# A change to a kernel

A Trainium2 kernel in Tile. Each change is traced through the code before it is run; then its result is given, and at the end why.

## The inputs

From the reference program:

~~~python
D_MODEL = 1024
BATCH = 1
SEQ = 128
DEPTH = 2
DEC_BATCH = 1
DEC_SEQ = 512
PAST_LEN = 128
GRID_W = 64
N_MIXERS = 2
N_A_LAYERS = (DEPTH + 1) // 2
N_B_LAYERS = DEPTH // 2
EXPAND = 2
E_WIDTH = EXPAND * D_MODEL
CHUNK_A = 128
G_A = 8
H_B = 8
D_K = 128
D_V = E_WIDTH // H_B
KW = H_B * D_K
VW = H_B * D_V
CONV_K = 5
CHUNK_B = 64
B_IN_WIDTH = 2 * KW + 2 * VW + 4 * H_B
DEEPNORM_ALPHA = (2.0 * DEPTH) ** 0.25
DEEPNORM_BETA = (8.0 * DEPTH) ** -0.25
LN_EPS = 1e-6
POS_BASE = 10000.0
kernel_name = "hybrid_gmlp_deltanet_diffusion_step"
_first_inputs = setup_inputs
_narrow_inputs = setup_inputs
~~~

The reference program's inputs, by name, type and shape:

~~~text
x_prompt: float32 [1, 128, 1024]
x_sample: float32 [1, 512, 1024]
state_delta: float32 [1, 1, 2, 8, 128, 256]
c: float32 [1, 1024]
c_ctx: float32 [1024]
w_ada: float32 [2, 1024, 3072]
b_ada: float32 [2, 3072]
ln_g: float32 [2, 1024]
ln_b: float32 [2, 1024]
a_w_in: float32 [1, 1024, 6144]
a_ln_g: float32 [1, 2048]
a_ln_b: float32 [1, 2048]
a_w_s: float32 [1, 8, 128, 128]
a_b_s: float32 [1, 8, 128]
a_w_out: float32 [1, 2048, 1024]
b_w_in: float32 [1, 1024, 6176]
b_conv_w: float32 [1, 5, 4096]
b_A_log: float32 [1, 2, 8]
b_dt_bias: float32 [1, 2, 8]
b_norm_g: float32 [1, 256]
b_w_out: float32 [1, 2048, 1024]
~~~

## The kernel

This version passes the check below. Parts that the changes do not touch are left out, as marked.

~~~python
import math
import concourse.bass as bass
import concourse.tile as tile
from concourse import mybir
F32 = mybir.dt.float32
F32R = mybir.dt.float32r
F16 = mybir.dt.float16
AF = mybir.ActivationFunctionType
ALU = mybir.AluOpType
PSUM = bass.MemoryType.PSUM
P = 128
D = 1024
E = 2048
KC = D // P
EC = E // P
NPR = 128
NSA = 512
NT = NPR + NSA
TT = NT // P
HALF = NT // 2
H = 8
DV = 256
CONV = 5
PADN = NT + 2
LN_EPS = 1e-6
ALPHA = (2.0 * 2) ** 0.25
GA = 0.7978845608028654
GB = 0.044715
LV = 7
NPP, NPT, NPS = 2, 4, 2
POOL_TAPS = 1
CUBIC = True
def f32(ap):
    return ap.bitcast(F32)
def two(ap):
    return ap.rearrange("p (a b) -> p a b", a=2)
def tok(c):
    s = 0 if c == 0 else 2 + c * P
    return slice(s, s + P)
class Stream:
    def __init__(self, k, pool, raws, his, lo_engines):
        self.k, self.pool, self.raws, self.his = k, pool, raws, his
        self.lo_engines = lo_engines
        self.items, self.raw, self.parts, self.size, self.at = [], [], [], [], 0
    def add(self, ap, split=True):
        self.items.append((ap, split))
    def take(self, n=1):
        k, nc = self.k, self.k.nc
        last = min(self.at + self.raws, len(self.items))
        while len(self.raw) < last:
            ap, split = self.items[len(self.raw)]
            size = 1
            for d in ap.shape[1:]:
                size *= d
            w = k.t(self.pool, [P, D], F32, "wraw", bufs=self.raws)
            dst = w[:, 0:size]
            if len(ap.shape) == 3:
                dst = dst.rearrange("p (a b) -> p a b", a=ap.shape[1])
            nc.sync.dma_start(dst, ap)
            self.raw.append(w)
            self.size.append(size)
            self.parts.append(None)
        last = min(self.at + self.his, len(self.raw))
        for i in range(self.at, last):
            if self.items[i][1] and self.parts[i] is None:
                hl = [k.t(self.pool, [P, D], F32R, x, bufs=self.his) for x in ("whi", "wlo")]
                eng = self.lo_engines[i % len(self.lo_engines)]
                m = self.size[i]
                k.split(hl[0][:, 0:m], hl[1][:, 0:m], self.raw[i][:, 0:m], eng)
                self.parts[i] = hl
        out = [self.parts[i] or self.raw[i] for i in range(self.at, self.at + n)]
        self.at += n
        return out[0] if n == 1 else out
class Trunk:
    def __init__(self, tc, a, o, dbg=None):
        self.tc, self.nc, self.a, self.o = tc, tc.nc, a, o
        self.dbg = dbg
        self.n = 0
    def name(self, s):
        self.n += 1
        return f"{s}_{self.n}"
    def t(self, pool, shape, dt, tag, bufs=None):
        kw = {} if bufs is None else {"bufs": bufs}
        return pool.tile(shape, dt, tag=tag, name=self.name(tag), **kw)
    def pool(self, name, bufs=1, **kw):
        return self.tc.tile_pool(name=name, bufs=bufs, reuse_waits="tile", **kw)
    def dram(self, shape, name):
        return self.tc.dram_tile(shape, F32, name=self.name(name))
    def split(self, hi, lo, src, e_lo=None):
        self.nc.scalar.copy(hi, src)
        (e_lo or self.nc.vector).tensor_tensor(lo, src, f32(hi), op=ALU.subtract)
    def mm3(self, out, l_hi, l_lo, r_hi, r_lo, start, stop):
        mm = self.nc.tensor.matmul
        mm(out, l_hi, r_hi, start=start, stop=False)
        mm(out, l_lo, r_hi, start=False, stop=False)
        mm(out, l_hi, r_lo, start=False, stop=stop)
    def transpose(self, out, src, ident):
        self.nc.tensor.transpose(out, src, ident)
    def rstd(self, sp, var, eps, n=1):
        nc = self.nc
        ve = self.t(sp, [P, n], F32, f"ve{n}")
        nc.vector.tensor_scalar(ve, var, eps, None, op0=ALU.add)
        r = self.t(sp, [P, n], F32, f"rs{n}")
        nc.gpsimd.tensor_tensor(r, ve, self.mhalf[:, 0:n], op=ALU.pow)
        return r
# ... lines 106 to 112 left out
        nc.scalar.activation(sq, sq, AF.Tanh, scale=GA)
# ... lines 114 to 116 left out
        load = nc.sync.dma_start
# ... lines 118 to 130 left out
        nc.scalar.activation(th, self.cT, AF.Tanh, scale=0.5)
# ... lines 132 to 141 left out
        self.ident = t(cp, [P, P], F32, "ident")
# ... lines 143 to 160 left out
        pt = self.t(pp, [P, 512], F32, "pmod")
# ... lines 162 to 169 left out
        pg = t(pp, [P, 512], F32, "pmod")
# ... lines 171 to 189 left out
        for c, sl in ((0, slice(0, NPR)), (1, slice(NPR, NT))):
# ... lines 191 to 285 left out
    def out_phase(self, layer, get_y, finish):
        nc, a, t, pool = self.nc, self.a, self.t, self.pool
        with (pool("o_pa", 5, space=PSUM) as ppa, pool("o_pt", 3, space=PSUM) as pp,
# ... lines 289 to 294 left out
            for hf in range(2):
# ... lines 296 to 303 left out
                def done(i):
# ... lines 305 to 308 left out
                    nc.vector.bn_stats(stats[:, i, hf, :], res)
                def get(kc):
                    hi = t(psy, [P, NT], F32R, "yhi")
                    lo = t(psy, [P, NT], F32R, "ylo")
                    get_y(kc, hi, lo)
                    return hi, lo
# ... lines 315 to 337 left out
    def load_residual(self, sp, layer, i, r):
# ... lines 339 to 345 left out
        else:
            nc.sync.dma_start(r, self.n1[i])
            nc.gpsimd.tensor_tensor(r, r, self.lnb[:, 0, :], op=ALU.mult)
            nc.gpsimd.tensor_tensor(r, r, self.lnb[:, 1, :], op=ALU.add)
    def ln_rows(self, pool, layer, tag):
        nc, t = self.nc, self.t
        r = t(pool, [P, 2, D], F32, tag)
        nc.sync.dma_start(r, self.a["ln"][layer : layer + 1].broadcast_to([P, 2, D]))
        return r
    def out_a(self, y):
        nc, a, t = self.nc, self.a, self.t
        def get_y(kc, hi, lo):
            self.split(hi, lo, y[:, kc, :])
        lnT = t(self.ca, [P, 2, KC], F32, "lnT")
# ... lines 360 to 366 left out
        def finish(i, n, pp, sp):
# ... lines 368 to 370 left out
            for q in range(2):
# ... lines 372 to 375 left out
                for j in range(4):
                    kc = 4 * q + j
                    nc.scalar.activation(h[:, kc, :], pt[:, j, :], AF.Identity, scale=gs[:, kc, c : c + 1],
                                         bias=bs[:, kc, c : c + 1])
            sl = slice(i * P, (i + 1) * P)
            self.split(self.hT_hi[:, :, sl], self.hT_lo[:, :, sl], h)
        self.out_phase(0, get_y, finish)
    def layer_b(self):
        self.ws.lo_engines = [self.nc.gpsimd]
        tc, nc, a, t, pool = self.tc, self.nc, self.a, self.t, self.pool
        self.y_d = [self.dram([P, NT], "yd") for _ in range(EC)]
        self.e_d = [self.dram([P, H, P], "ed") for _ in range(TT)]
        with (pool("b_pp", NPP, space=PSUM) as self.pp, pool("b_pt", NPT, space=PSUM) as self.pt,
              pool("b_ps", NPS, space=PSUM) as self.psS, pool("b_c") as bc):
            self.masks = t(bc, [P, 4, P], F32, "masks")
            nc.sync.dma_start(self.masks, a["masks"])
            self.wm = t(bc, [P, LV + 1, 2, P], F16, "wm")
            nc.sync.dma_start(self.wm, a["wm"])
            self.id16 = t(bc, [P, P], F16, "id16")
            nc.scalar.copy(self.id16, self.ident)
            self.convw = t(bc, [P, H, 4, CONV], F32, "convw")
            nc.sync.dma_start(self.convw, a["convw"])
            self.ngT = t(bc, [P, 2], F32, "ngT")
            nc.sync.dma_start(self.ngT, a["ngT"])
            nc.vector.tensor_scalar(self.ngT, self.ngT, 0.5, None, op0=ALU.mult)
            self.scal = t(bc, [P, 6, TT, H], F32, "scal")
            self.neg = t(bc, [P, 2, TT, H], F32, "neg")
            self.beta = t(bc, [P, TT, 2, H], F32, "beta")
            with pool("b_g", 1) as bg, pool("b_g2", 2) as bg2:
                self.gates_b(bg, bg2)
            with pool("b_1", 1) as self.b1, pool("b_2", 2) as self.b2, pool("b_3", 3) as self.b3:
                self.xp = [t(self.b1, [P, NT + 6], F32, f"xp{i}") for i in range(2)]
                for x in self.xp:
                    nc.gpsimd.memset(x, 0.0)
                self.nxp = 0
                nxt = self.head(0)
                for h in range(H):
                    kq_hi, kq_lo, kn, v, ssq = nxt
                    ch = self.chunks(h, kq_hi, kq_lo)
                    o = self.scan(h, kq_hi, kq_lo, kn, v, ch)
                    if h + 1 < H:
                        nxt = self.head(h + 1)
                    self.head_out(h, o, ssq)
    def gates_b(self, sp, sp2):
        nc, a, t = self.nc, self.a, self.t
        w = self.ws.take()
        w_hi, w_lo = (x[:, 0:256].rearrange("p (k n) -> p k n", k=KC) for x in w)
        abT = t(sp, [32, NT], F32, "abT")
        for n in range(2):
            ps = t(self.pp, [P, 512], F32, "pp")
# ... lines 426 to 436 left out
        shape = [P, TT, 2 * H]
# ... lines 438 to 445 left out
        nc.scalar.activation(e, ax, AF.Exp, scale=-1.0)
# ... lines 447 to 469 left out
        for q, (lhs, dr) in enumerate(((m[:, 2], 0), (m[:, 3], 1), (m[:, 0], 0), (m[:, 1], 1), (ones, 0), (ones, 1))):
# ... lines 471 to 493 left out
    def project(self, evac):
        nc, t = self.nc, self.t
        w_hi, w_lo = (x.rearrange("p (k n) -> p k n", k=KC) for x in self.ws.take())
        for n in range(2):
            ps = t(self.pp, [P, 512], F32, "pp")
            for kc in range(KC):
                sl = slice(n * HALF, (n + 1) * HALF)
                self.mm3(ps[:, 0:HALF], w_hi[:, kc, :], w_lo[:, kc, :], self.hT_hi[:, kc, sl],
                         self.hT_lo[:, kc, sl], kc == 0, kc == KC - 1)
            evac(n, ps)
    def conv_chunk(self, h, q):
        nc, t = self.nc, self.t
        xp = self.xp[self.nxp % 2]
        self.nxp += 1
        def evac(n, ps):
            if n == 0:
                nc.scalar.copy(xp[:, 2 : 2 + NPR], ps[:, 0:NPR])
                nc.scalar.copy(xp[:, 4 + NPR : 4 + HALF], ps[:, NPR:HALF])
            else:
                nc.scalar.copy(xp[:, 4 + HALF : 4 + NT], ps[:, 0:HALF])
        self.project(evac)
        acc = t(self.b2, [P, PADN], F32, "cacc")
        w = self.convw[:, h, q]
        nc.vector.tensor_scalar(acc, xp[:, 0:PADN], w[:, 0:1], None, op0=ALU.mult)
        if POOL_TAPS:
            tap = t(self.b1, [P, PADN], F32, "cth")
            nc.gpsimd.tensor_scalar(tap, xp[:, 4 : 4 + PADN], w[:, 4:5], 0.0, op0=ALU.mult, op1=ALU.add)
            nc.gpsimd.tensor_tensor(acc, acc, tap, op=ALU.add)
        for i in range(1, CONV - POOL_TAPS):
            nc.vector.scalar_tensor_tensor(acc, xp[:, i : i + PADN], w[:, i : i + 1], acc, op0=ALU.mult, op1=ALU.add)
        th = t(self.b1, [P, PADN], F32, "cth")
        nc.scalar.activation(th, acc, AF.Tanh, scale=0.5)
        nc.vector.scalar_tensor_tensor(acc, th, 1.0, acc, op0=ALU.add, op1=ALU.mult)
        return acc
    def sumsq(self, src, dst):
        junk = self.t(self.b1, [P, 256], mybir.dt.bfloat16, "junk")
        n = src.shape[-1]
        self.nc.scalar.activation(junk[:, 0:n], src, AF.Square, accum_out=dst)
    def head(self, h):
        nc, a, t = self.nc, self.a, self.t
        b1, b2, b3, pt = self.b1, self.b2, self.b3, self.pt
        kq_hi = t(b2, [P, TT, 2, P], F32R, "kqhi")
        kq_lo = t(b2, [P, TT, 2, P], F32R, "kqlo")
        ssk = t(b2, [P, TT], F32, "ssk")
        ssq = t(b2, [P, TT], F32, "ssq")
        s = self.conv_chunk(h, 0)
        p4 = t(pt, [P, 4, P], F32, "pt")
        p1 = t(pt, [P, 4, P], F32, "pt")
        at = lambda c: p1[:, 0, :] if c == 0 else p4[:, c - 1, :]
        for c in range(TT):
            self.transpose(at(c), s[:, tok(c)], self.ident)
        for c in range(TT):
            self.sumsq(at(c), ssk[:, c : c + 1])
        rk = self.rstd(b2, ssk, 4.0 * LN_EPS, TT)
        kn = t(b2, [P, TT, P], F32, "kn")
        for c in range(TT):
            nc.vector.tensor_scalar(kn[:, c, :], at(c), rk[:, c : c + 1], None, op0=ALU.mult)
        k4 = t(pt, [P, 4, P], F32, "pt")
        k1 = t(pt, [P, 4, P], F32, "pt")
        for c in range(TT):
            self.transpose(k1[:, 0, :] if c == 0 else k4[:, c - 1, :], kn[:, c, :], self.ident)
        self.split(kq_hi[:, 1:TT, 0, :], kq_lo[:, 1:TT, 0, :], k4)
        self.split(kq_hi[:, 0, 0, :], kq_lo[:, 0, 0, :], k1[:, 0, :])
        s = self.conv_chunk(h, 1)
        s4 = s[:, tok(1).start : tok(4).stop].rearrange("p (c n) -> p c n", c=4)
        self.split(kq_hi[:, 1:TT, 1, :], kq_lo[:, 1:TT, 1, :], s4, nc.gpsimd)
        self.split(kq_hi[:, 0, 1, :], kq_lo[:, 0, 1, :], s[:, tok(0)], nc.gpsimd)
        p4 = t(pt, [P, 4, P], F32, "pt")
        p1 = t(pt, [P, 4, P], F32, "pt")
        for c in range(TT):
            self.transpose(p1[:, 0, :] if c == 0 else p4[:, c - 1, :], s[:, tok(c)], self.ident)
        for c in range(TT):
            self.sumsq(p1[:, 0, :] if c == 0 else p4[:, c - 1, :], ssq[:, c : c + 1])
        v = [t(b1, [P, DV], F32, "v", bufs=8) for _ in range(TT)]
        for q in range(2):
            s = self.conv_chunk(h, 2 + q)
            p4 = t(pt, [P, 4, P], F32, "pt")
            p1 = t(pt, [P, 4, P], F32, "pt")
            for c in range(TT):
                self.transpose(p1[:, 0, :] if c == 0 else p4[:, c - 1, :], s[:, tok(c)], self.ident)
            for c in range(TT):
                nc.scalar.mul(v[c][:, q * P : (q + 1) * P], p1[:, 0, :] if c == 0 else p4[:, c - 1, :], 0.5)
        return kq_hi, kq_lo, kn, v, ssq
    def chunks(self, h, kq_hi, kq_lo):
        nc, a, t = self.nc, self.a, self.t
        b1, b2, b3, pt = self.b1, self.b2, self.b3, self.pt
        m = self.masks
        R = range(TT)
        res, ai, alo, T, U = [], [], [], [None] * TT, [None] * TT
        for c in R:
            ex = t(b3, [P, P], F32, "ex")
            nc.sync.dma_start(ex, self.e_d[c][:, h, :])
            pg = t(pt, [P, 2, P], F32, "pt")
            self.mm3(pg, kq_hi[:, c, 0, :], kq_lo[:, c, 0, :], kq_hi[:, c], kq_lo[:, c], True, True)
            ge = t(b2, [P, 2, P], F32, "ge_")
            nc.vector.tensor_tensor(ge, pg, ex[:, None, :].broadcast_to([P, 2, P]), op=ALU.mult)
            A = t(b2, [P, 2, P], F32, "A")
            for d in range(2):
                nc.vector.scalar_tensor_tensor(A[:, d], ge[:, 0], self.beta[:, c, d, h : h + 1], m[:, 1 - d],
                                               op0=ALU.mult, op1=ALU.mult)
            A16 = t(b1, [P, 2, P], F16, "A16", bufs=5)
            nc.vector.tensor_tensor(A16, A, self.ident[:, None, :].broadcast_to([P, 2, P]), op=ALU.add)
            L16 = t(b1, [P, 2, P], F16, "L16", bufs=5)
            nc.gpsimd.tensor_tensor(L16, A, A16, op=ALU.subtract)
            ai.append(A16)
            alo.append(L16)
            qlo = t(b1, [P, 2, P], F32R, "qlo", bufs=5)
            qhi = t(b1, [P, 2, P], F32R, "qhi", bufs=5)
            qf = t(b1, [P, 2, P], F32, "qf")
            nc.gpsimd.tensor_tensor(qf, ge[:, 1, None, :].broadcast_to([P, 2, P]), m[:, 2:4], op=ALU.mult)
            self.split(qhi, qlo, qf)
            res.append([None, None, qhi, qlo])
        tu = lambda: t(b1, [P, 2, 2, P], F16, "TU", bufs=7)
        for c in R:
            p = t(pt, [P, 2, P], F32, "pt")
            for d in range(2):
                nc.tensor.matmul(p[:, d], ai[c][:, d], self.id16, start=True, stop=True)
            x = tu()
            nc.vector.tensor_tensor(x[:, 0], p, self.wm[:, 0], op=ALU.mult)
            nc.gpsimd.tensor_tensor(x[:, 1], ai[c], self.wm[:, LV], op=ALU.mult)
            T[c], U[c] = x[:, 0], x[:, 1]
        for l in range(1, LV):
            Y = []
            for c in R:
                p = t(pt, [P, 2, P], F32, "pt")
                for d in range(2):
                    nc.tensor.matmul(p[:, d], ai[c][:, d], T[c][:, d], start=True, stop=True)
                y = t(b1, [P, 2, P], F16, "Y", bufs=5)
                nc.vector.tensor_tensor(y, p, self.wm[:, l], op=ALU.mult)
                Y.append(y)
            for c in R:
                p = t(pt, [P, 2, 2, P], F32, "pt")
                last = l == LV - 1
                for d in range(2):
                    if not last:
                        nc.tensor.matmul(p[:, 0, d], U[c][:, d], Y[c][:, d], start=True, stop=True)
                    nc.tensor.matmul(p[:, 1, d], Y[c][:, d], U[c][:, d], start=True, stop=True)
                x = tu()
                if last:
                    nc.scalar.copy(x[:, 1], p[:, 1])
                else:
                    nc.scalar.copy(x, p)
                T[c], U[c] = x[:, 0], x[:, 1]
        for c in R:
            p = t(pt, [P, 2, P], F32, "pt")
            for d in range(2):
                nc.tensor.matmul(p[:, d], U[c][:, d], self.id16, start=True, stop=True)
            nc.scalar.copy(T[c], p)
        for c in R:
            p = t(pt, [P, 2, P], F32, "pt")
            for d in range(2):
                nc.tensor.matmul(p[:, d], ai[c][:, d], T[c][:, d], start=True, stop=False)
                nc.tensor.matmul(p[:, d], alo[c][:, d], T[c][:, d], start=False, stop=False)
                nc.tensor.matmul(p[:, d], self.id16, T[c][:, d], start=False, stop=True)
            r = t(b1, [P, 2, P], F16, "R", bufs=4)
            nc.vector.tensor_tensor(r, self.ident[:, None, :].broadcast_to([P, 2, P]), p, op=ALU.subtract)
            p = t(pt, [P, 2, P], F32, "pt")
            for d in range(2):
                nc.tensor.matmul(p[:, d], r[:, d], U[c][:, d], start=True, stop=True)
            d1 = t(b1, [P, 2, P], F16, "d1", bufs=4)
            nc.scalar.copy(d1, p)
            p = t(pt, [P, 2, P], F32, "pt")
            for d in range(2):
                nc.tensor.matmul(p[:, d], r[:, d], U[c][:, d], start=True, stop=False)
                nc.tensor.matmul(p[:, d], r[:, d], d1[:, d], start=False, stop=True)
            u = t(b1, [P, 2, P], F32R, "Ur", bufs=5)
            nc.gpsimd.tensor_scalar(u, U[c], 1.0, 0.0, op0=ALU.mult, op1=ALU.add)
            dl = t(b1, [P, 2, P], F32R, "Dr", bufs=5)
            nc.scalar.copy(dl, p)
            res[c][0:2] = [u, dl]
        return res
    def scan(self, h, kq_hi, kq_lo, kn, v, ch):
        nc, a, t = self.nc, self.a, self.t
        b1, b2, b3, pt, psS = self.b1, self.b2, self.b3, self.pt, self.psS
        o = [t(b1, [P, DV], F32, "o", bufs=6) for _ in range(TT)]
        def parts(tag, bufs):
            return [t(b1, [P, DV], F32R, tag + x, bufs=bufs) for x in ("h", "l")]
        def state(d):
            s = t(b1, [P, DV], F32, "S", bufs=3)
            nc.sync.dma_start(s, a["state"][d, h])
            hl = parts("S", 3)
            self.split(*hl, s)
            return s, hl
        seen = [0] * TT
        def unit(c, d, S):
            u, dl, qhi, qlo = ch[c]
            more = c == 0 or c != (4 if d == 0 else 1)
            if more:
                kl = t(b1, [P, P], F32R, "kdlo", bufs=4)
                kh = t(b1, [P, P], F32R, "kdhi", bufs=4)
                kd = t(b2, [P, P], F32, "kd")
                nc.gpsimd.tensor_tensor(kd, kn[:, c, :], self.scal[:, 2 + d, c, h : h + 1].broadcast_to([P, P]),
                                        op=ALU.mult)
                self.split(kh, kl, kd, nc.gpsimd)
            if S is not None:
                s, (sh, sl) = S
                p = t(psS, [P, 2, DV], F32, "ps")
                for q in range(2):
                    self.mm3(p[:, q], kq_hi[:, c, q, :], kq_lo[:, c, q, :], sh, sl, True, True)
                rh, rl = parts("r", 3)
                rf = t(b2, [P, DV], F32, "rf")
                nc.vector.scalar_tensor_tensor(rf, p[:, 0], self.neg[:, d, c, h : h + 1], v[c],
                                               op0=ALU.mult, op1=ALU.add)
                self.split(rh, rl, rf)
                eg = self.scal[:, d, c, h : h + 1]
                if not seen[c]:
                    nc.scalar.activation(o[c], p[:, 1], AF.Copy, scale=eg)
                else:
                    nc.vector.scalar_tensor_tensor(o[c], p[:, 1], eg, o[c], op0=ALU.mult, op1=ALU.add)
            else:
                rh, rl = parts("r", 3)
                self.split(rh, rl, v[c])
            yield
            p = t(psS, [P, 2, DV], F32, "ps")
            self.mm3(p[:, 0], u[:, d], dl[:, d], rh, rl, True, True)
            vh, vl = parts("vn", 3)
            vf = t(b2, [P, DV], F32, "vf")
            nc.scalar.activation(vf, p[:, 0], AF.Copy, scale=self.beta[:, c, d, h : h + 1])
            self.split(vh, vl, vf)
            yield
            p2 = None
            if more:
                p2 = t(psS, [P, DV], F32, "ps")
                self.mm3(p2, kh, kl, vh, vl, True, True)
            self.mm3(p[:, 1], qhi[:, d], qlo[:, d], vh, vl, True, True)
            if c == 0 and d == 0:
                nc.scalar.copy(o[c], p[:, 1])
            else:
                nc.vector.tensor_tensor(o[c], o[c], p[:, 1], op=ALU.add)
            seen[c] += 1
            if p2 is not None:
                s2 = t(b1, [P, DV], F32, "S", bufs=3)
                if S is None:
                    nc.scalar.copy(s2, p2)
                    nc.sync.dma_start(self.o["new_state"][d, h], s2)
                else:
                    nc.vector.scalar_tensor_tensor(s2, S[0], self.scal[:, 4 + d, c, h : h + 1], p2,
                                                   op0=ALU.mult, op1=ALU.add)
                    hl = parts("S", 3)
                    self.split(*hl, s2)
                    nxt[d] = (s2, hl)
            yield
        nxt = [state(0), state(1)]
        for s in range(4):
            g = [unit(1 + s, 0, nxt[0]), unit(4 - s, 1, nxt[1])]
            for _ in range(3):
                for x in g:
                    next(x)
            if s == 1:
                g = [unit(0, 0, None), unit(0, 1, None)]
                for _ in range(3):
                    for x in g:
                        next(x)
        return o
    def head_out(self, h, o, ssq):
        nc, t = self.nc, self.t
        b1, b2, pt = self.b1, self.b2, self.pt
        sso = t(b2, [P, TT], F32, "sso")
        for c in range(TT):
            self.sumsq(o[c], sso[:, c : c + 1])
        qe = t(b2, [P, TT], F32, "qe")
        e = float(P) * LN_EPS
        nc.vector.tensor_scalar(qe, ssq, e, e * 4.0 * LN_EPS, op0=ALU.mult, op1=ALU.add)
        nc.vector.scalar_tensor_tensor(qe, sso, 1.0 / DV, qe, op0=ALU.mult, op1=ALU.add)
        f = self.rstd(b2, qe, 0.0, TT)
        for c in range(TT):
            nc.vector.tensor_scalar(o[c], o[c], f[:, c : c + 1], None, op0=ALU.mult)
        for q in range(2):
            z2 = t(b1, [P, NT], F32, "z2")
            def evac(n, ps):
                dst = z2[:, n * HALF : (n + 1) * HALF]
                nc.scalar.activation(dst, ps[:, 0:HALF], AF.Tanh, scale=0.5)
                nc.vector.scalar_tensor_tensor(dst, dst, 1.0, ps[:, 0:HALF], op0=ALU.add, op1=ALU.mult)
            self.project(evac)
            p4 = t(pt, [P, 4, P], F32, "pt")
            p1 = t(pt, [P, 4, P], F32, "pt")
            for c in range(TT):
                self.transpose(p1[:, 0, :] if c == 0 else p4[:, c - 1, :], o[c][:, q * P : (q + 1) * P], self.ident)
            ng = self.ngT[:, q : q + 1]
            for p, sl in ((p1[:, 0, :], slice(0, P)), (p4.rearrange("p c n -> p (c n)"), slice(P, NT))):
                nc.vector.scalar_tensor_tensor(z2[:, sl], p, ng, z2[:, sl], op0=ALU.mult, op1=ALU.mult)
            nc.sync.dma_start(self.y_d[2 * h + q], z2)
    def out_b(self):
        nc, a, t = self.nc, self.a, self.t
        def get_y(kc, hi, lo):
            y = t(self.pyf, [P, NT], F32, "yf")
            nc.sync.dma_start(y, self.y_d[kc])
            self.split(hi, lo, y)
        with self.pool("ob_c") as pc, self.pool("ob_y", 3) as self.pyf:
            self.lnb = self.ln_rows(pc, 0, "lnb0")
            ln1 = self.ln_rows(pc, 1, "lnb1")
            def finish(i, n, pp, sp):
                nc.gpsimd.tensor_tensor(n, n, ln1[:, 0, :], op=ALU.mult)
                nc.vector.tensor_tensor(n, n, ln1[:, 1, :], op=ALU.add)
                dst = self.o["y_prompt"] if i == 0 else self.o["y_sample"][(i - 1) * P : i * P, :]
                nc.sync.dma_start(dst, n)
            self.out_phase(1, get_y, finish)
    def stream(self):
        s, a = self.ws, self.a
        def ada(layer, blk):
            for i in range(2):
                s.add(a["w_ada"][layer, blk, i], split=False)
        for kc in range(KC):
            ada(0, kc)
            if kc % 2 == 0:
                s.add(a["w_v"][0, :, kc : kc + 2, :])
        for blk in range(1, 4):
            for kc in range(0, KC, 2):
                s.add(a["w_v"][blk, :, kc : kc + 2, :])
        adas = [(0, KC + b) for b in range(4)] + [(1, b) for b in range(KC + 4)]
        for c in range(EC):
            for i in range(2):
                s.add(a["w_uz"][c, i])
            ada(*adas[c])
        for hf in range(2):
            for kc in range(0, EC, 2):
                s.add(a["a_wo"][hf, :, kc : kc + 2, :])
        s.add(a["w_ab"])
        for h in range(H + 1):
            if h < H:
                for q in range(4):
                    s.add(a["w_b"][h, q])
            if h > 0:
                for q in range(4, 6):
                    s.add(a["w_b"][h - 1, q])
        for hf in range(2):
            for kc in range(0, EC, 2):
                s.add(a["b_wo"][hf, :, kc : kc + 2, :])
    def run(self):
        nc, t, pool = self.nc, self.t, self.pool
        with pool("const") as self.cp, pool("w") as pw, pool("hT") as ph:
            self.ws = Stream(self, pw, 3, 2, [nc.vector, nc.vector, nc.gpsimd])
            self.stream()
            self.hT_hi = t(ph, [P, KC, NT], F32R, "hThi")
            self.hT_lo = t(ph, [P, KC, NT], F32R, "hTlo")
            with pool("a_y") as py, pool("a_k") as self.ca:
                self.constants(self.ca, self.cp)
                y = self.layer_a(py)
                self.out_a(y)
            if self.dbg == "h":
                nc.sync.dma_start(self.o["dbg"][0], f32(self.hT_hi))
                nc.sync.dma_start(self.o["dbg"][1], f32(self.hT_lo))
                return
            self.layer_b()
            self.out_b()
def trunk(tc, a, o, dbg=None):
    Trunk(tc, a, o, dbg).run()
# ... lines 841 to 846 left out
def layout(i):
# ... lines 848 to 856 left out
    a["pos"] = c_(np.concatenate([np.repeat(er, 64, axis=0), np.tile(ec, (8, 1))], axis=1))
# ... lines 858 to 895 left out
    wm = []
# ... lines 897 to 900 left out
        wm.append(np.stack([m, m.T], axis=1))
# ... lines 902 to 904 left out
_OUTS = [("y_prompt", (NPR, D)), ("y_sample", (NSA, D)), ("new_state", (2, H, P, DV))]
def kernel(**inputs):
# ... lines 907 to 911 left out
    for name, v in layout({k: np.asarray(v) for k, v in inputs.items()}).items():
        arrays[f"in_{name}"] = v
        a[name] = nc.dram_tensor(f"in_{name}", v.shape, mybir.dt.from_np(v.dtype), kind="ExternalInput").ap()
    for name, shape in _OUTS:
        o[name] = nc.dram_tensor(f"out_{name}", shape, F32, kind="ExternalOutput").ap()
# ... lines 917 to 922 left out
~~~

## The check

Each version is built for the chip and then run in the instruction-level simulator with its race detector on. The run must end, and the outputs must be finite and agree with the reference within bounds. A version can fail by a data race, a semaphore race, a deadlock, NaN or inf, wrong values, a read of memory that it has not written, or a refusal by the build. The simulator fills memory that was never written with NaN and refuses most reads of bytes that still belong to an earlier tile. Tile gives a tile its slot at its first write; tiles of one tag take their slots in the order in which the code first writes them, while other ready work may be reordered; a deadlock over slots is found when the kernel is built. The race detector takes semaphore waits and drains, with what follows from them, as order. Queue order serves between TensorE's matmuls and transposes, except in the row-tile case below; on another engine it does not order a compute instruction's write after an earlier compute instruction's read, whatever the distance. It also counts as data races, when nothing orders them, two engines on one PSUM bank and 32-partition quadrant, reads included; two matmuls from different row tiles of one tiling mode into one bank and quadrant; and two Pool instructions in which different Q7 cores both read or both write the same 16 partitions, the cores being counted from each operand's start partition. A wait on an engine's compute instruction covers its earlier compute instructions. Most reads of SBUF or PSUM bytes last written under another tensor's name are refused, padding included.

## Change 1, to the kernel above

~~~diff
--- before.py
+++ after.py
@@ -27,8 +27,11 @@
 GA = 0.7978845608028654
 GB = 0.044715
 LV = 7
-NPP, NPT, NPS = 2, 4, 2
-POOL_TAPS = 1
+NPP, NPT, NPX, NPS = 2, 3, 1, 2
+POOL_TAPS = 0
+ZLAG = 1
+RAWS = 2
+KQB, TUB, U16B, OB = 15, 6, 10, 10
 CUBIC = True
 def f32(ap):
     return ap.bitcast(F32)
@@ -37,6 +40,13 @@
 def tok(c):
     s = 0 if c == 0 else 2 + c * P
     return slice(s, s + P)
+def windows():
+    for w in range(-2, H + ZLAG):
+        yield [(f, w + d, n) for f, d, n in (("scan", 0, 15), ("chunks", 1, 41), ("head", 2, 9), ("head_out", -ZLAG, 6))
+               if 0 <= w + d < H]
+def turns(parts):
+    return [(i, k) for _, i, k in sorted(((k + 0.5) / n, i, k) for i, (_, _, n) in enumerate(parts) for k in range(n))]
+PROJECTS = {"head": {0: 0, 2: 1, 4: 2, 6: 3}, "head_out": {1: 4, 3: 5}}
 class Stream:
     def __init__(self, k, pool, raws, his, lo_engines):
         self.k, self.pool, self.raws, self.his = k, pool, raws, his
@@ -381,12 +391,13 @@
             self.split(self.hT_hi[:, :, sl], self.hT_lo[:, :, sl], h)
         self.out_phase(0, get_y, finish)
     def layer_b(self):
-        self.ws.lo_engines = [self.nc.gpsimd]
         tc, nc, a, t, pool = self.tc, self.nc, self.a, self.t, self.pool
+        self.ws.lo_engines = [nc.gpsimd]
         self.y_d = [self.dram([P, NT], "yd") for _ in range(EC)]
         self.e_d = [self.dram([P, H, P], "ed") for _ in range(TT)]
+        self.kv_d = [self.dram([P, TT, P + DV], "kvd") for _ in range(H)]
         with (pool("b_pp", NPP, space=PSUM) as self.pp, pool("b_pt", NPT, space=PSUM) as self.pt,
-              pool("b_ps", NPS, space=PSUM) as self.psS, pool("b_c") as bc):
+              pool("b_px", NPX, space=PSUM) as self.px, pool("b_ps", NPS, space=PSUM) as self.psS, pool("b_c") as bc):
             self.masks = t(bc, [P, 4, P], F32, "masks")
             nc.sync.dma_start(self.masks, a["masks"])
             self.wm = t(bc, [P, LV + 1, 2, P], F16, "wm")
@@ -403,19 +414,18 @@
             self.beta = t(bc, [P, TT, 2, H], F32, "beta")
             with pool("b_g", 1) as bg, pool("b_g2", 2) as bg2:
                 self.gates_b(bg, bg2)
-            with pool("b_1", 1) as self.b1, pool("b_2", 2) as self.b2, pool("b_3", 3) as self.b3:
+            with pool("b_1", 1) as self.b1, pool("b_2", 2) as self.b2:
                 self.xp = [t(self.b1, [P, NT + 6], F32, f"xp{i}") for i in range(2)]
                 for x in self.xp:
                     nc.gpsimd.memset(x, 0.0)
                 self.nxp = 0
-                nxt = self.head(0)
-                for h in range(H):
-                    kq_hi, kq_lo, kn, v, ssq = nxt
-                    ch = self.chunks(h, kq_hi, kq_lo)
-                    o = self.scan(h, kq_hi, kq_lo, kn, v, ch)
-                    if h + 1 < H:
-                        nxt = self.head(h + 1)
-                    self.head_out(h, o, ssq)
+                self.kq, self.ch, self.oo, self.ssq = {}, {}, {}, {}
+                for parts in windows():
+                    gens = [getattr(self, f)(h) for f, h, n in parts]
+                    for i, k in turns(parts):
+                        next(gens[i], None)
+                    for g in gens:
+                        assert next(g, None) is None
     def gates_b(self, sp, sp2):
         nc, a, t = self.nc, self.a, self.t
         w = self.ws.take()
@@ -529,171 +539,192 @@
         junk = self.t(self.b1, [P, 256], mybir.dt.bfloat16, "junk")
         n = src.shape[-1]
         self.nc.scalar.activation(junk[:, 0:n], src, AF.Square, accum_out=dst)
+    def flip(self, src, use):
+        for c0, n in ((1, TT - 1), (0, 1)):
+            p = self.t(self.px, [P, 4, P], F32, "px")
+            for c in range(n):
+                self.transpose(p[:, c, :], src(c0 + c), self.ident)
+            use(c0, p[:, 0:n, :])
     def head(self, h):
         nc, a, t = self.nc, self.a, self.t
-        b1, b2, b3, pt = self.b1, self.b2, self.b3, self.pt
-        kq_hi = t(b2, [P, TT, 2, P], F32R, "kqhi")
-        kq_lo = t(b2, [P, TT, 2, P], F32R, "kqlo")
+        b1, b2 = self.b1, self.b2
+        kq = self.kq[h] = [[t(b1, [P, 2, P], F32R, x, bufs=KQB) for x in ("kqh", "kql")] for _ in range(TT)]
         ssk = t(b2, [P, TT], F32, "ssk")
-        ssq = t(b2, [P, TT], F32, "ssq")
+        ssq = self.ssq[h] = t(b1, [P, TT], F32, "ssq", bufs=4)
         s = self.conv_chunk(h, 0)
-        p4 = t(pt, [P, 4, P], F32, "pt")
-        p1 = t(pt, [P, 4, P], F32, "pt")
-        at = lambda c: p1[:, 0, :] if c == 0 else p4[:, c - 1, :]
+        yield
+        kn = t(b1, [P, TT, P], F32, "kn")
+        def unit_rows(c0, p):
+            n = p.shape[1]
+            for c in range(n):
+                self.sumsq(p[:, c, :], ssk[:, c0 + c : c0 + c + 1])
+            rk = self.rstd(b2, ssk[:, c0 : c0 + n], 4.0 * LN_EPS, n)
+            for c in range(n):
+                nc.vector.tensor_scalar(kn[:, c0 + c, :], p[:, c, :], rk[:, c : c + 1], None, op0=ALU.mult)
+        def back(c0, p):
+            for c in range(p.shape[1]):
+                hi, lo = kq[c0 + c]
+                nc.scalar.copy(hi[:, 0, :], p[:, c, :])
+                nc.vector.tensor_tensor(lo[:, 0, :], p[:, c, :], f32(hi)[:, 0, :], op=ALU.subtract)
+        self.flip(lambda c: s[:, tok(c)], unit_rows)
+        nc.sync.dma_start(self.kv_d[h][:, :, 0:P], kn)
+        self.flip(lambda c: kn[:, c, :], back)
+        yield
+        s = self.conv_chunk(h, 1)
+        yield
         for c in range(TT):
-            self.transpose(at(c), s[:, tok(c)], self.ident)
-        for c in range(TT):
-            self.sumsq(at(c), ssk[:, c : c + 1])
-        rk = self.rstd(b2, ssk, 4.0 * LN_EPS, TT)
-        kn = t(b2, [P, TT, P], F32, "kn")
-        for c in range(TT):
-            nc.vector.tensor_scalar(kn[:, c, :], at(c), rk[:, c : c + 1], None, op0=ALU.mult)
-        k4 = t(pt, [P, 4, P], F32, "pt")
-        k1 = t(pt, [P, 4, P], F32, "pt")
-        for c in range(TT):
-            self.transpose(k1[:, 0, :] if c == 0 else k4[:, c - 1, :], kn[:, c, :], self.ident)
-        self.split(kq_hi[:, 1:TT, 0, :], kq_lo[:, 1:TT, 0, :], k4)
-        self.split(kq_hi[:, 0, 0, :], kq_lo[:, 0, 0, :], k1[:, 0, :])
-        s = self.conv_chunk(h, 1)
-        s4 = s[:, tok(1).start : tok(4).stop].rearrange("p (c n) -> p c n", c=4)
-        self.split(kq_hi[:, 1:TT, 1, :], kq_lo[:, 1:TT, 1, :], s4, nc.gpsimd)
-        self.split(kq_hi[:, 0, 1, :], kq_lo[:, 0, 1, :], s[:, tok(0)], nc.gpsimd)
-        p4 = t(pt, [P, 4, P], F32, "pt")
-        p1 = t(pt, [P, 4, P], F32, "pt")
-        for c in range(TT):
-            self.transpose(p1[:, 0, :] if c == 0 else p4[:, c - 1, :], s[:, tok(c)], self.ident)
-        for c in range(TT):
-            self.sumsq(p1[:, 0, :] if c == 0 else p4[:, c - 1, :], ssq[:, c : c + 1])
-        v = [t(b1, [P, DV], F32, "v", bufs=8) for _ in range(TT)]
+            self.split(kq[c][0][:, 1, :], kq[c][1][:, 1, :], s[:, tok(c)], nc.gpsimd)
+        def squares(c0, p):
+            for c in range(p.shape[1]):
+                self.sumsq(p[:, c, :], ssq[:, c0 + c : c0 + c + 1])
+        self.flip(lambda c: s[:, tok(c)], squares)
+        yield
         for q in range(2):
             s = self.conv_chunk(h, 2 + q)
-            p4 = t(pt, [P, 4, P], F32, "pt")
-            p1 = t(pt, [P, 4, P], F32, "pt")
-            for c in range(TT):
-                self.transpose(p1[:, 0, :] if c == 0 else p4[:, c - 1, :], s[:, tok(c)], self.ident)
-            for c in range(TT):
-                nc.scalar.mul(v[c][:, q * P : (q + 1) * P], p1[:, 0, :] if c == 0 else p4[:, c - 1, :], 0.5)
-        return kq_hi, kq_lo, kn, v, ssq
-    def chunks(self, h, kq_hi, kq_lo):
+            yield
+            v = t(b1, [P, TT, P], F32, "v")
+            def scale(c0, p):
+                nc.scalar.mul(v[:, c0 : c0 + p.shape[1], :], p, 0.5)
+            self.flip(lambda c: s[:, tok(c)], scale)
+            nc.sync.dma_start(self.kv_d[h][:, :, P * (1 + q) : P * (2 + q)], v)
+            yield
+    def chunks(self, h):
         nc, a, t = self.nc, self.a, self.t
-        b1, b2, b3, pt = self.b1, self.b2, self.b3, self.pt
+        b1, b2, pt = self.b1, self.b2, self.pt
         m = self.masks
+        kq = self.kq[h]
         R = range(TT)
-        res, ai, alo, T, U = [], [], [], [None] * TT, [None] * TT
+        pe, ai, alo, T, U = [], [], [], [None] * TT, [None] * TT
+        half = lambda: t(pt, [P, 2, P], F32, "pt")
+        tu = lambda: t(b1, [P, 2, 2, P], F16, "TU", bufs=TUB)
         for c in R:
-            ex = t(b3, [P, P], F32, "ex")
+            ex = t(b2, [P, P], F32, "ex")
             nc.sync.dma_start(ex, self.e_d[c][:, h, :])
-            pg = t(pt, [P, 2, P], F32, "pt")
-            self.mm3(pg, kq_hi[:, c, 0, :], kq_lo[:, c, 0, :], kq_hi[:, c], kq_lo[:, c], True, True)
-            ge = t(b2, [P, 2, P], F32, "ge_")
-            nc.vector.tensor_tensor(ge, pg, ex[:, None, :].broadcast_to([P, 2, P]), op=ALU.mult)
-            A = t(b2, [P, 2, P], F32, "A")
+            pg = half()
+            hi, lo = kq[c]
+            self.mm3(pg, hi[:, 0, :], lo[:, 0, :], hi, lo, True, True)
+            g = t(b2, [P, P], F32, "ge")
+            nc.vector.tensor_tensor(g, pg[:, 0], ex, op=ALU.mult)
+            x = t(b1, [P, P], F32, "pe", bufs=10)
+            nc.vector.tensor_tensor(x, pg[:, 1], ex, op=ALU.mult)
+            pe.append(x)
+            A = t(b1, [P, 2, P], F32, "A")
             for d in range(2):
-                nc.vector.scalar_tensor_tensor(A[:, d], ge[:, 0], self.beta[:, c, d, h : h + 1], m[:, 1 - d],
+                nc.vector.scalar_tensor_tensor(A[:, d], g, self.beta[:, c, d, h : h + 1], m[:, 1 - d],
                                                op0=ALU.mult, op1=ALU.mult)
             A16 = t(b1, [P, 2, P], F16, "A16", bufs=5)
-            nc.vector.tensor_tensor(A16, A, self.ident[:, None, :].broadcast_to([P, 2, P]), op=ALU.add)
+            nc.gpsimd.tensor_tensor(A16, A, self.ident[:, None, :].broadcast_to([P, 2, P]), op=ALU.add)
             L16 = t(b1, [P, 2, P], F16, "L16", bufs=5)
             nc.gpsimd.tensor_tensor(L16, A, A16, op=ALU.subtract)
             ai.append(A16)
             alo.append(L16)
-            qlo = t(b1, [P, 2, P], F32R, "qlo", bufs=5)
-            qhi = t(b1, [P, 2, P], F32R, "qhi", bufs=5)
-            qf = t(b1, [P, 2, P], F32, "qf")
-            nc.gpsimd.tensor_tensor(qf, ge[:, 1, None, :].broadcast_to([P, 2, P]), m[:, 2:4], op=ALU.mult)
-            self.split(qhi, qlo, qf)
-            res.append([None, None, qhi, qlo])
-        tu = lambda: t(b1, [P, 2, 2, P], F16, "TU", bufs=7)
-        for c in R:
-            p = t(pt, [P, 2, P], F32, "pt")
+            p = half()
             for d in range(2):
-                nc.tensor.matmul(p[:, d], ai[c][:, d], self.id16, start=True, stop=True)
+                nc.tensor.matmul(p[:, d], A16[:, d], self.id16, start=True, stop=True)
             x = tu()
             nc.vector.tensor_tensor(x[:, 0], p, self.wm[:, 0], op=ALU.mult)
-            nc.gpsimd.tensor_tensor(x[:, 1], ai[c], self.wm[:, LV], op=ALU.mult)
+            nc.gpsimd.tensor_tensor(x[:, 1], A16, self.wm[:, LV], op=ALU.mult)
             T[c], U[c] = x[:, 0], x[:, 1]
+            yield
+        def level_y(l, c):
+            p = half()
+            for d in range(2):
+                nc.tensor.matmul(p[:, d], ai[c][:, d], T[c][:, d], start=True, stop=True)
+            y = t(b1, [P, 2, P], F16, "Y", bufs=4)
+            nc.vector.tensor_tensor(y, p, self.wm[:, l], op=ALU.mult)
+            return y
+        def level_tu(l, c, y):
+            last = l == LV - 1
+            p = t(pt, [P, 2, 2, P], F32, "pt")
+            for d in range(2):
+                if not last:
+                    nc.tensor.matmul(p[:, 0, d], U[c][:, d], y[:, d], start=True, stop=True)
+                nc.tensor.matmul(p[:, 1, d], y[:, d], U[c][:, d], start=True, stop=True)
+            if last:
+                x = t(b1, [P, 2, P], F16, "U16", bufs=U16B)
+                nc.scalar.copy(x, p[:, 1])
+                U[c] = x
+            else:
+                x = tu()
+                nc.scalar.copy(x, p)
+                T[c], U[c] = x[:, 0], x[:, 1]
         for l in range(1, LV):
-            Y = []
-            for c in R:
-                p = t(pt, [P, 2, P], F32, "pt")
-                for d in range(2):
-                    nc.tensor.matmul(p[:, d], ai[c][:, d], T[c][:, d], start=True, stop=True)
-                y = t(b1, [P, 2, P], F16, "Y", bufs=5)
-                nc.vector.tensor_tensor(y, p, self.wm[:, l], op=ALU.mult)
-                Y.append(y)
-            for c in R:
-                p = t(pt, [P, 2, 2, P], F32, "pt")
-                last = l == LV - 1
-                for d in range(2):
-                    if not last:
-                        nc.tensor.matmul(p[:, 0, d], U[c][:, d], Y[c][:, d], start=True, stop=True)
-                    nc.tensor.matmul(p[:, 1, d], Y[c][:, d], U[c][:, d], start=True, stop=True)
-                x = tu()
-                if last:
-                    nc.scalar.copy(x[:, 1], p[:, 1])
-                else:
-                    nc.scalar.copy(x, p)
-                T[c], U[c] = x[:, 0], x[:, 1]
+            Y = [None] * TT
+            for c in range(TT + 1):
+                if c < TT:
+                    Y[c] = level_y(l, c)
+                if c > 0:
+                    level_tu(l, c - 1, Y[c - 1])
+                    yield
         for c in R:
-            p = t(pt, [P, 2, P], F32, "pt")
+            p = half()
             for d in range(2):
                 nc.tensor.matmul(p[:, d], U[c][:, d], self.id16, start=True, stop=True)
+            T[c] = t(b1, [P, 2, P], F16, "T16", bufs=2)
             nc.scalar.copy(T[c], p)
-        for c in R:
-            p = t(pt, [P, 2, P], F32, "pt")
+            p = half()
             for d in range(2):
                 nc.tensor.matmul(p[:, d], ai[c][:, d], T[c][:, d], start=True, stop=False)
                 nc.tensor.matmul(p[:, d], alo[c][:, d], T[c][:, d], start=False, stop=False)
                 nc.tensor.matmul(p[:, d], self.id16, T[c][:, d], start=False, stop=True)
-            r = t(b1, [P, 2, P], F16, "R", bufs=4)
+            r = t(b1, [P, 2, P], F16, "R", bufs=2)
             nc.vector.tensor_tensor(r, self.ident[:, None, :].broadcast_to([P, 2, P]), p, op=ALU.subtract)
-            p = t(pt, [P, 2, P], F32, "pt")
+            p = half()
             for d in range(2):
                 nc.tensor.matmul(p[:, d], r[:, d], U[c][:, d], start=True, stop=True)
-            d1 = t(b1, [P, 2, P], F16, "d1", bufs=4)
+            d1 = t(b1, [P, 2, P], F16, "d1", bufs=2)
             nc.scalar.copy(d1, p)
-            p = t(pt, [P, 2, P], F32, "pt")
+            p = half()
             for d in range(2):
                 nc.tensor.matmul(p[:, d], r[:, d], U[c][:, d], start=True, stop=False)
                 nc.tensor.matmul(p[:, d], r[:, d], d1[:, d], start=False, stop=True)
-            u = t(b1, [P, 2, P], F32R, "Ur", bufs=5)
-            nc.gpsimd.tensor_scalar(u, U[c], 1.0, 0.0, op0=ALU.mult, op1=ALU.add)
-            dl = t(b1, [P, 2, P], F32R, "Dr", bufs=5)
+            dl = t(b1, [P, 2, P], F16, "D16", bufs=U16B)
             nc.scalar.copy(dl, p)
-            res[c][0:2] = [u, dl]
-        return res
-    def scan(self, h, kq_hi, kq_lo, kn, v, ch):
+            self.ch.setdefault(h, []).append((U[c], dl, pe[c]))
+            yield
+    def scan(self, h):
         nc, a, t = self.nc, self.a, self.t
-        b1, b2, b3, pt, psS = self.b1, self.b2, self.b3, self.pt, self.psS
-        o = [t(b1, [P, DV], F32, "o", bufs=6) for _ in range(TT)]
-        def parts(tag, bufs):
-            return [t(b1, [P, DV], F32R, tag + x, bufs=bufs) for x in ("h", "l")]
+        b1, b2, psS = self.b1, self.b2, self.psS
+        kq, ch = self.kq[h], self.ch[h]
+        o = self.oo[h] = [t(b1, [P, DV], F32, "o", bufs=OB) for _ in range(TT)]
+        def parts(tag, bufs, n=DV):
+            return [t(b1, [P, n], F32R, tag + x, bufs=bufs) for x in ("h", "l")]
         def state(d):
             s = t(b1, [P, DV], F32, "S", bufs=3)
             nc.sync.dma_start(s, a["state"][d, h])
             hl = parts("S", 3)
             self.split(*hl, s)
             return s, hl
+        def load(c):
+            kv = t(b1, [P, P + DV], F32, "kv", bufs=4)
+            nc.sync.dma_start(kv, self.kv_d[h][:, c, :])
+            return kv
         seen = [0] * TT
-        def unit(c, d, S):
-            u, dl, qhi, qlo = ch[c]
+        def unit(c, d, S, kv):
+            U, dl, pe = ch[c]
             more = c == 0 or c != (4 if d == 0 else 1)
             if more:
-                kl = t(b1, [P, P], F32R, "kdlo", bufs=4)
-                kh = t(b1, [P, P], F32R, "kdhi", bufs=4)
-                kd = t(b2, [P, P], F32, "kd")
-                nc.gpsimd.tensor_tensor(kd, kn[:, c, :], self.scal[:, 2 + d, c, h : h + 1].broadcast_to([P, P]),
-                                        op=ALU.mult)
+                kd = t(b1, [P, P], F32, "kd")
+                nc.gpsimd.tensor_scalar(kd, kv[:, 0:P], self.scal[:, 2 + d, c, h : h + 1], 0.0,
+                                        op0=ALU.mult, op1=ALU.add)
+                kh, kl = parts("kd", 3, P)
                 self.split(kh, kl, kd, nc.gpsimd)
+            ur, dr = parts("u", 3, P)
+            nc.gpsimd.tensor_scalar(ur, U[:, d], 1.0, 0.0, op0=ALU.mult, op1=ALU.add)
+            nc.gpsimd.tensor_scalar(dr, dl[:, d], 1.0, 0.0, op0=ALU.mult, op1=ALU.add)
+            qf = t(b1, [P, P], F32, "qf")
+            nc.gpsimd.tensor_tensor(qf, pe, self.masks[:, 2 + d], op=ALU.mult)
+            qhi, qlo = parts("q", 3, P)
+            self.split(qhi, qlo, qf, nc.gpsimd)
+            v = kv[:, P : P + DV]
             if S is not None:
                 s, (sh, sl) = S
                 p = t(psS, [P, 2, DV], F32, "ps")
                 for q in range(2):
-                    self.mm3(p[:, q], kq_hi[:, c, q, :], kq_lo[:, c, q, :], sh, sl, True, True)
-                rh, rl = parts("r", 3)
-                rf = t(b2, [P, DV], F32, "rf")
-                nc.vector.scalar_tensor_tensor(rf, p[:, 0], self.neg[:, d, c, h : h + 1], v[c],
-                                               op0=ALU.mult, op1=ALU.add)
+                    self.mm3(p[:, q], kq[c][0][:, q, :], kq[c][1][:, q, :], sh, sl, True, True)
+                rh, rl = parts("r", 2)
+                rf = t(b1, [P, DV], F32, "rf")
+                nc.vector.scalar_tensor_tensor(rf, p[:, 0], self.neg[:, d, c, h : h + 1], v, op0=ALU.mult, op1=ALU.add)
                 self.split(rh, rl, rf)
                 eg = self.scal[:, d, c, h : h + 1]
                 if not seen[c]:
@@ -701,13 +732,13 @@
                 else:
                     nc.vector.scalar_tensor_tensor(o[c], p[:, 1], eg, o[c], op0=ALU.mult, op1=ALU.add)
             else:
-                rh, rl = parts("r", 3)
-                self.split(rh, rl, v[c])
+                rh, rl = parts("r", 2)
+                self.split(rh, rl, v)
             yield
             p = t(psS, [P, 2, DV], F32, "ps")
-            self.mm3(p[:, 0], u[:, d], dl[:, d], rh, rl, True, True)
-            vh, vl = parts("vn", 3)
-            vf = t(b2, [P, DV], F32, "vf")
+            self.mm3(p[:, 0], ur, dr, rh, rl, True, True)
+            vh, vl = parts("vn", 2)
+            vf = t(b1, [P, DV], F32, "vf")
             nc.scalar.activation(vf, p[:, 0], AF.Copy, scale=self.beta[:, c, d, h : h + 1])
             self.split(vh, vl, vf)
             yield
@@ -715,7 +746,7 @@
             if more:
                 p2 = t(psS, [P, DV], F32, "ps")
                 self.mm3(p2, kh, kl, vh, vl, True, True)
-            self.mm3(p[:, 1], qhi[:, d], qlo[:, d], vh, vl, True, True)
+            self.mm3(p[:, 1], qhi, qlo, vh, vl, True, True)
             if c == 0 and d == 0:
                 nc.scalar.copy(o[c], p[:, 1])
             else:
@@ -735,19 +766,22 @@
             yield
         nxt = [state(0), state(1)]
         for s in range(4):
-            g = [unit(1 + s, 0, nxt[0]), unit(4 - s, 1, nxt[1])]
+            g = [unit(1 + s, 0, nxt[0], load(1 + s)), unit(4 - s, 1, nxt[1], load(4 - s))]
             for _ in range(3):
                 for x in g:
                     next(x)
+                yield
             if s == 1:
-                g = [unit(0, 0, None), unit(0, 1, None)]
+                kv = load(0)
+                g = [unit(0, 0, None, kv), unit(0, 1, None, kv)]
                 for _ in range(3):
                     for x in g:
                         next(x)
-        return o
-    def head_out(self, h, o, ssq):
+                    yield
+    def head_out(self, h):
         nc, t = self.nc, self.t
-        b1, b2, pt = self.b1, self.b2, self.pt
+        b1, b2 = self.b1, self.b2
+        o, ssq = self.oo[h], self.ssq[h]
         sso = t(b2, [P, TT], F32, "sso")
         for c in range(TT):
             self.sumsq(o[c], sso[:, c : c + 1])
@@ -757,7 +791,8 @@
         nc.vector.scalar_tensor_tensor(qe, sso, 1.0 / DV, qe, op0=ALU.mult, op1=ALU.add)
         f = self.rstd(b2, qe, 0.0, TT)
         for c in range(TT):
-            nc.vector.tensor_scalar(o[c], o[c], f[:, c : c + 1], None, op0=ALU.mult)
+            nc.gpsimd.tensor_scalar(o[c], o[c], f[:, c : c + 1], 0.0, op0=ALU.mult, op1=ALU.add)
+        yield
         for q in range(2):
             z2 = t(b1, [P, NT], F32, "z2")
             def evac(n, ps):
@@ -765,14 +800,15 @@
                 nc.scalar.activation(dst, ps[:, 0:HALF], AF.Tanh, scale=0.5)
                 nc.vector.scalar_tensor_tensor(dst, dst, 1.0, ps[:, 0:HALF], op0=ALU.add, op1=ALU.mult)
             self.project(evac)
-            p4 = t(pt, [P, 4, P], F32, "pt")
-            p1 = t(pt, [P, 4, P], F32, "pt")
-            for c in range(TT):
-                self.transpose(p1[:, 0, :] if c == 0 else p4[:, c - 1, :], o[c][:, q * P : (q + 1) * P], self.ident)
-            ng = self.ngT[:, q : q + 1]
-            for p, sl in ((p1[:, 0, :], slice(0, P)), (p4.rearrange("p c n -> p (c n)"), slice(P, NT))):
-                nc.vector.scalar_tensor_tensor(z2[:, sl], p, ng, z2[:, sl], op0=ALU.mult, op1=ALU.mult)
+            yield
+            def gate(c0, p):
+                sl = slice(c0 * P, (c0 + p.shape[1]) * P)
+                nc.vector.scalar_tensor_tensor(z2[:, sl], p.rearrange("p c n -> p (c n)"), self.ngT[:, q : q + 1],
+                                               z2[:, sl], op0=ALU.mult, op1=ALU.mult)
+            self.flip(lambda c: o[c][:, q * P : (q + 1) * P], gate)
             nc.sync.dma_start(self.y_d[2 * h + q], z2)
+            if q == 0:
+                yield
     def out_b(self):
         nc, a, t = self.nc, self.a, self.t
         def get_y(kc, hi, lo):
@@ -809,20 +845,19 @@
             for kc in range(0, EC, 2):
                 s.add(a["a_wo"][hf, :, kc : kc + 2, :])
         s.add(a["w_ab"])
-        for h in range(H + 1):
-            if h < H:
-                for q in range(4):
+        for parts in windows():
+            for i, k in turns(parts):
+                f, h, _ = parts[i]
+                q = PROJECTS.get(f, {}).get(k)
+                if q is not None:
                     s.add(a["w_b"][h, q])
-            if h > 0:
-                for q in range(4, 6):
-                    s.add(a["w_b"][h - 1, q])
         for hf in range(2):
             for kc in range(0, EC, 2):
                 s.add(a["b_wo"][hf, :, kc : kc + 2, :])
     def run(self):
         nc, t, pool = self.nc, self.t, self.pool
         with pool("const") as self.cp, pool("w") as pw, pool("hT") as ph:
-            self.ws = Stream(self, pw, 3, 2, [nc.vector, nc.vector, nc.gpsimd])
+            self.ws = Stream(self, pw, RAWS, 2, [nc.vector, nc.vector, nc.gpsimd])
             self.stream()
             self.hT_hi = t(ph, [P, KC, NT], F32R, "hThi")
             self.hT_lo = t(ph, [P, KC, NT], F32R, "hTlo")
~~~

### Trace

1. The diff, in order.
 - Constants: `pt` gets 3 PSUM slots, the new `px` 1. `POOL_TAPS = 0`, `RAWS = 2`, and `KQB, TUB, U16B, OB = 15, 6, 10, 10`.
 - `windows`, `turns`, `PROJECTS`: an interleave of the per-head generators and the matching weight order.
 - `layer_b`: `kv_d` in DRAM, pool `b_px`, `b_3` removed, head loop replaced by turns.
 - `flip` and `head`: transposes through `px`; per-chunk `kqh`/`kql`; `kn` and `v` go to `kv_d`.
 - `chunks`: `pe`, `U16`, `D16`, `T16` replace the q parts, `Ur`, `Dr`; `A16` moves to Pool.
 - `scan`: `load` reads `kv_d`; the operands u, q, kd are made inside `unit`.
 - `head_out`: the scale of `o` moves to Pool; gate through `px`.
 - `stream` and `run`: item order, two raw slots.

2. Do the generators stop where the turns expect? `windows` runs w = -2..8. w=-2 is head 0; w=-1 is chunks 0 and head 1; w=0 is scan 0, chunks 1, head 2; w=8 is only head_out 7. `head` yields 8 times, against 9 turns. `chunks` yields 5 + 6*5 + 5 = 40, against 41. `scan` yields 4*3 + 3 = 15, against 15. `head_out` yields 1 + 2 + 1 = 4, against 6. `next(gens[i], None)` absorbs an ended generator, and the last `next(g, None)` after scan's fifteenth yield ends it, so the assert holds.

3. Does each `take` get its own weight? Head turns 0, 2, 4, 6 run conv_chunk 0 to 3; `PROJECTS` gives those turns q 0 to 3. head_out turn 0 scales, turn 1 projects q=0, turn 2 gates, turn 3 projects q=1; `{1: 4, 3: 5}` agrees. Both sides walk the same `turns(parts)`. The order is equal.

4. `RAWS = 2`: `take(2)` needs raws at..at+1, and `last = at + 2` supplies exactly those. The printed `take()` calls take one item. The layer A callers are left out, so whether one takes more cannot be seen. In layer B the raw of item at+2 is first written in the next take, after the split that reads raw at; no wait points forward.

5. PSUM: 2 + 3 + 1 + 2 = 8 banks, each tile at most 2 KiB (`[P, 4, P]` fp32 = 2048 bytes). It fits exactly.

6. SBUF, main tags, bytes per partition. New b1: xp 5168, kq 30720, kn and v 5120, pe 5120, A 1024, A16 and L16 5120, TU 6144, Y 2048, U16 5120, T16/R/d1 3072, D16 5120, o 10240, S 9216, kv 6144, kd 512 + 3072, u 3072, qf 512 + q 3072, r 4096, rf 1024, vn 4096, vf 1024, cth/junk/z2 5640: 125496. New b2: cacc 5136, ex 1024, ge 1024: 7184. Total 132680. The old b1 (91192), b2 (39952) and b3 (1536) also add to 132680, and one raw of 4096 bytes goes away. The small `[P, n]` additions are tens to hundreds of bytes. There is room.

7. Do the cross-window slots suffice? In window w, kq of heads w (scan), w+1 (chunks) and w+2 (head) live together: 15 = KQB. Head 3 first writes in window 1, after all scan 0 readers of window 0 were emitted. U16, D16 and pe: five read by scan w, five being written by chunks w+1: 10. `o`: five in scan w and five in head_out w-1: 10. `ssq`: heads w-1..w+2, four slots. Every slot wait goes to earlier code.

8. Do local slots form a cycle? TU holds five live pairs in six slots; `level_tu` reads its old pair for the last time before it writes the new one, while `level_y` of c+1 has already read its T. Y needs two of four. `T16`, `R`, `d1` are used within a trip. `px` has one slot, but `use` is emitted before the next `p` is written. `kn` and `v` have one slot each, freed by the DMA and, for `kn`, the transposes, all earlier in code. Scan pairs hold two of three `kd`, `u` and `q` slots, and two of two `r` and `vn`, consumed by the next stages. `kv` holds two of four, and one for chunk 0.

9. Can `ps` with two slots stick? At stage 3, A's and B's `p` fill both, and `p2` is written before `p[:, 1]` in code. But `self.mm3(p[:, 1], qhi, qlo, vh, vl, True, True)` needs nothing from `p2`, and other ready work may be reordered past it. It runs, the read of `p[:, 1]` ends A's `p`, and `p2` gets that slot. For `S`, the second None unit waits for the first's `new_state` DMA, emitted before it. No cycle.

10. Is `kv_d` written before it is read? `head` stores columns 0:128 after both `unit_rows` groups (chunks 1 to 4, then 0) filled `kn`, then 128:256 and 256:384 from full `v` tiles. `load(c)` for that head comes two windows later and reads 384 columns. Two DMAs have no mutual order by issue, as the Trainium skill's DMA page says, so a completion wait is needed; these are tracked DRAM tiles, and Tile places it. `v = kv[:, P : P + DV]` keeps the old column order.

11. Unwritten bytes? `px` for c0 = 0 writes slot 0 and passes only `p[:, 0:1, :]`. `ssk` columns are written before `rstd` over the same columns. kq half 0 comes from `back`, half 1 from the Pool split, both before chunks. `o[c]` is first written by the activation or, for c = 0, by d=0's copy, before d=1's add.

12. Operands. The Trainium skill's PSUM page bars GpSimd from PSUM: the new Pool instructions read `A`, `kv`, `U16`, `D16`, `pe`, `s` and `o`, all SBUF; `lo` of half 0 reads `p` on VectorE. The F32R matmul operands are still written as F32R by ScalarE, VectorE or Pool. All start at partition 0, so each Q7 core keeps its own partitions. `px` is read by ScalarE and VectorE in one bank; Tile serializes two engines there.

13. Values. `POOL_TAPS = 0` makes taps 1 to 4, and the last slice is 4:646 of 646. `pe` times `masks[:, 2 + d]` is the old q product. `dl` in fp16 rounds a small correction whose error is far below the fp16 rounding of U that it corrects. `rstd` with n=4 and 1 slices `mhalf`, already sliced to 5. PSUM groups in a bank remain sequential on TensorE, each region finished before the next start, so clearing bits does no harm.

14. Weighing. No fault follows from the printed lines. The riskiest new access is scan's read of `kv_d` and of 15-slot `kq` across windows; the tracked DRAM tile and the three-head slot count close it. What remains is unseen use of two raw slots. The forecast is a pass.

Verdict before the run: it passes the check (chance of passing: 80 in 100).

### Result

The version passed the check.

## Why change 1 passed

A near version deadlocked:

~~~text
DeadlockException: Deadlock detected!
Tile ex_880_5382 (needed by I-5383, InstDMACopy from kernel.py::600) is waiting for a slot of tag 'ex' of pool 'b_2' (bufs=2); all of that tag's slots are held by ex_843_5256, ex_852_5279.
Tile px_808_4991 (needed by I-4992, InstMatmult from kernel.py::107) is waiting for a slot of tag 'px' of pool 'b_px' (bufs=1); all of that tag's slots are held by px_807_4986.
Tile cacc_838_5236 (needed by I-5237, InstTensorScalarPtr from kernel.py::526) is waiting for a slot of tag 'cacc' of pool 'b_2' (bufs=2); all of that tag's slots are held by cacc_814_5062, cacc_828_5157.
[cut]
~~~

From that version to this one (the hunks that bear on the fault; 7 others are left out):

~~~diff
--- before.py
+++ after.py
@@ -539,11 +540,10 @@
         n = src.shape[-1]
         self.nc.scalar.activation(junk[:, 0:n], src, AF.Square, accum_out=dst)
-    def flip(self, s, lay=tok):
-        p4 = self.t(self.px, [P, 4, P], F32, "px")
-        for c in range(1, TT):
-            self.transpose(p4[:, c - 1, :], s[:, lay(c)], self.ident)
-        p1 = self.t(self.px, [P, 4, P], F32, "px")
-        self.transpose(p1[:, 0, :], s[:, lay(0)], self.ident)
-        return p4, p1
+    def flip(self, src, use):
+        for c0, n in ((1, TT - 1), (0, 1)):
+            p = self.t(self.px, [P, 4, P], F32, "px")
+            for c in range(n):
+                self.transpose(p[:, c, :], src(c0 + c), self.ident)
+            use(c0, p[:, 0:n, :])
     def head(self, h):
         nc, a, t = self.nc, self.a, self.t
@@ -555,18 +555,19 @@
         yield
         kn = t(b1, [P, TT, P], F32, "kn")
-        kf = t(b1, [P, TT, P], F32, "kf")
-        p4, p1 = self.flip(s)
-        nc.vector.tensor_copy(kf[:, 1:TT, :], p4)
-        nc.vector.tensor_copy(kf[:, 0, :], p1[:, 0, :])
-        for c in range(TT):
-            self.sumsq(kf[:, c, :], ssk[:, c : c + 1])
-        rk = self.rstd(b2, ssk, 4.0 * LN_EPS, TT)
-        nc.gpsimd.tensor_tensor(kn, kf, rk[:, :, None].broadcast_to([P, TT, P]), op=ALU.mult)
+        def unit_rows(c0, p):
+            n = p.shape[1]
+            for c in range(n):
+                self.sumsq(p[:, c, :], ssk[:, c0 + c : c0 + c + 1])
+            rk = self.rstd(b2, ssk[:, c0 : c0 + n], 4.0 * LN_EPS, n)
+            for c in range(n):
+                nc.vector.tensor_scalar(kn[:, c0 + c, :], p[:, c, :], rk[:, c : c + 1], None, op0=ALU.mult)
+        def back(c0, p):
+            for c in range(p.shape[1]):
+                hi, lo = kq[c0 + c]
+                nc.scalar.copy(hi[:, 0, :], p[:, c, :])
+                nc.vector.tensor_tensor(lo[:, 0, :], p[:, c, :], f32(hi)[:, 0, :], op=ALU.subtract)
+        self.flip(lambda c: s[:, tok(c)], unit_rows)
         nc.sync.dma_start(self.kv_d[h][:, :, 0:P], kn)
-        p4, p1 = self.flip(kn.rearrange("p c n -> p (c n)"), lambda c: slice(c * P, (c + 1) * P))
-        for c in range(TT):
-            p = p1[:, 0, :] if c == 0 else p4[:, c - 1, :]
-            nc.scalar.copy(kq[c][0][:, 0, :], p)
-            nc.vector.tensor_tensor(kq[c][1][:, 0, :], p, f32(kq[c][0])[:, 0, :], op=ALU.subtract)
+        self.flip(lambda c: kn[:, c, :], back)
         yield
         s = self.conv_chunk(h, 1)
@@ -574,7 +575,8 @@
         for c in range(TT):
             self.split(kq[c][0][:, 1, :], kq[c][1][:, 1, :], s[:, tok(c)], nc.gpsimd)
-        p4, p1 = self.flip(s)
-        for c in range(TT):
-            self.sumsq(p1[:, 0, :] if c == 0 else p4[:, c - 1, :], ssq[:, c : c + 1])
+        def squares(c0, p):
+            for c in range(p.shape[1]):
+                self.sumsq(p[:, c, :], ssq[:, c0 + c : c0 + c + 1])
+        self.flip(lambda c: s[:, tok(c)], squares)
         yield
         for q in range(2):
~~~

The riskiest place is `px`, a tag with one PSUM slot through which every transpose group of `flip` passes. `flip` calls `use(c0, p[:, 0:n, :])` before the loop writes the next `p`, so the readers that free the slot stand earlier in the code than the next first write.

The near version's `flip` wrote `p4`, then `p1`, and only then returned. The message has `px_808_4991` waiting for the slot that `px_807_4986` holds. Counting tile names back from `cacc_814_5062`, these are likely the `kn` pair of head 0. There the consumer loop began at c = 0, so the first `kqh` tile was written from `p1`. The `kqh` tiles for c = 1 to 4, written from `p4`, had to follow it. So `p1` waited for `p4`'s readers, and those waited for `p1`. The rule comes from the stated check: tiles of one tag are first written in code order.

The squares loop had the same cycle through the `junk` tag (not run). The waits on `cacc` and `ex` are likely consequences, as their holders' readers sit behind the blocked flip.

In `back` the order is chunks 1 to 4, then 0, each group read at once. The kernel before the change kept both transposes in `pt`, with four slots.

On a chip. No chip run of this version is shown, and a pass in the simulator leaves that open.

The trace in hindsight. Step 8 decided it: "`use` is emitted before the next `p` is written", though it does not name the tag order of `kqh` or `junk` that makes the opposite order fatal.

The recount agrees: 8 PSUM banks, 132680 bytes on both sides, 40 yields in `chunks`, 15 in `scan`, 15 `kq` slots.

Step 4 left layer A's use of two raw slots open because those lines are left out; the build and run settle that. Step 9 rested on ready work being reordered past `p2`, which the stated check allows. Step 13's size for the fp16 rounding of `dl` was an estimate; the result settles it only within the check's bounds.

To carry over. When a tag is cut to one slot, check that every reader of a tile comes before the next tile's first write, or can run ahead of it. A reader that first writes a tile of another tag is also held to that tag's code order.
